# A change to a kernel

A Trainium2 kernel in Tile. Each change is traced through the code before it is run; then its result is given, and at the end why.

## The reference

~~~python
import jax, jax.numpy as jnp
from jax import lax
import numpy as np
D_MODEL = 2048
BATCH = 1
SEQ = 256
DEPTH = 2
N_MEM = 256
NUM_MIXERS = 2
N_A = (DEPTH + 1) // 2
N_B = DEPTH // 2
MIX_WIDTH = (3 * D_MODEL) // 4
XA_HEADS = 4
XA_WIDTH = D_MODEL - MIX_WIDTH
XA_DIM = XA_WIDTH // XA_HEADS
HGRN_HEAD_DIM = 128
HGRN_HEADS = MIX_WIDTH // HGRN_HEAD_DIM
GLA_HEADS = 4
GLA_KEY_WIDTH = MIX_WIDTH // 2
GLA_DK = GLA_KEY_WIDTH // GLA_HEADS
GLA_DV = MIX_WIDTH // GLA_HEADS
GLA_GATE_RANK = 16
GLA_GATE_NORMALIZER = 16.0
CHUNK = 64
D_FF = ((8 * D_MODEL // 3 + 255) // 256) * 256
EPS = 1e-6
HGRN_IN = 4 * MIX_WIDTH + XA_WIDTH
GLA_IN = 2 * GLA_KEY_WIDTH + 2 * MIX_WIDTH + GLA_GATE_RANK + XA_WIDTH
kernel_name = "hgrn2_gla_interleaved_memxattn_trunk"
def _rmsnorm(x, gain):
    xf = x.astype(jnp.float32)
    y = xf * lax.rsqrt(jnp.mean(xf * xf, axis=-1, keepdims=True) + EPS)
    return (y * gain.astype(jnp.float32)).astype(x.dtype)
def _split_heads(t, n_heads):
    return t.reshape(t.shape[:-1] + (n_heads, t.shape[-1] // n_heads))
def _chunk_gated_linear_attention(q, k, v, log_a):
    b, t, h, dk = q.shape
    dv = v.shape[-1]
    n = t // CHUNK
    def to_chunks(u):
        return u.reshape(b, n, CHUNK, h, u.shape[-1]).transpose(1, 0, 3, 2, 4)
    mask = jnp.tril(jnp.ones((CHUNK, CHUNK), dtype=bool))
    def step(state, inp):
        qc, kc, vc, gc = inp
        cum = jnp.cumsum(gc, axis=2)
        inter = jnp.einsum('bhtd,bhde->bhte', qc * jnp.exp(cum), state)
        diff = cum[:, :, :, None, :] - cum[:, :, None, :, :]
        decay = jnp.exp(jnp.where(mask[:, :, None], diff, -jnp.inf))
        scores = jnp.einsum('bhtd,bhsd,bhtsd->bhts', qc, kc, decay)
        intra = jnp.einsum('bhts,bhse->bhte', scores, vc)
        last = cum[:, :, -1, :]
        new_state = jnp.exp(last)[..., None] * state + jnp.einsum(
            'bhsd,bhse->bhde', kc * jnp.exp(last[:, :, None, :] - cum), vc)
        return new_state, inter + intra
    s0 = jnp.zeros((b, h, dk, dv), jnp.float32)
    _, out = lax.scan(step, s0, (to_chunks(q), to_chunks(k), to_chunks(v), to_chunks(log_a)))
    return out.transpose(1, 0, 3, 2, 4).reshape(b, t, h, dv)
def _gated_head_norm(o, gain, gate_raw, n_heads):
    of = o * lax.rsqrt(jnp.mean(o * o, axis=-1, keepdims=True) + EPS) * gain.astype(jnp.float32)
    gate = jax.nn.silu(_split_heads(gate_raw.astype(jnp.float32), n_heads))
    y = of * gate
    return y.reshape(y.shape[:2] + (n_heads * y.shape[-1],))
def _hgrn2_mixer(hn, w_in, lb, onorm):
    f32 = jnp.float32
    proj = hn @ w_in
    q, f, i, g, xq = jnp.split(proj, [MIX_WIDTH, 2 * MIX_WIDTH, 3 * MIX_WIDTH, 4 * MIX_WIDTH], axis=-1)
    f = lb + (1.0 - lb) * jax.nn.sigmoid(f.astype(f32))
    log_f = jnp.log(f)
    k = 1.0 - f
    q = jax.nn.silu(q.astype(f32))
    o = _chunk_gated_linear_attention(
        _split_heads(q, HGRN_HEADS), _split_heads(k, HGRN_HEADS),
        _split_heads(i.astype(f32), HGRN_HEADS), _split_heads(log_f, HGRN_HEADS))
    y = _gated_head_norm(o, onorm, g, HGRN_HEADS)
    return y.astype(hn.dtype), xq
def _gla_mixer(hn, w_in, w_gk, b_gk, onorm):
    f32 = jnp.float32
    proj = hn @ w_in
    kw, w, r = GLA_KEY_WIDTH, MIX_WIDTH, GLA_GATE_RANK
    q, k, v, g, gk_low, xq = jnp.split(
        proj, [kw, 2 * kw, 2 * kw + w, 2 * kw + 2 * w, 2 * kw + 2 * w + r], axis=-1)
    log_a = jax.nn.log_sigmoid((gk_low @ w_gk + b_gk).astype(f32)) / GLA_GATE_NORMALIZER
    q = q.astype(f32) * (GLA_DK ** -0.5)
    o = _chunk_gated_linear_attention(
        _split_heads(q, GLA_HEADS), _split_heads(k.astype(f32), GLA_HEADS),
        _split_heads(v.astype(f32), GLA_HEADS), _split_heads(log_a, GLA_HEADS))
    y = _gated_head_norm(o, onorm, g, GLA_HEADS)
    return y.astype(hn.dtype), xq
def _memory_attention(xq, mem_n, w_kv):
    f32 = jnp.float32
    k, v = jnp.split(mem_n @ w_kv, 2, axis=-1)
    q = _split_heads(xq, XA_HEADS).astype(f32)
    k = _split_heads(k, XA_HEADS).astype(f32)
    v = _split_heads(v, XA_HEADS).astype(f32)
    s = jnp.einsum('bthd,bmhd->bhtm', q, k) * (XA_DIM ** -0.5)
    p = jax.nn.softmax(s, axis=-1)
    o = jnp.einsum('bhtm,bmhd->bthd', p, v)
    return o.reshape(o.shape[:2] + (XA_WIDTH,)).astype(xq.dtype)
def setup_inputs(seed: int = 0) -> dict:
    key = jax.random.key(seed)
    ks = jax.random.split(key, 20)
    f32 = jnp.float32
    def nrm(k, shape, scale):
        return jax.random.normal(k, shape, f32) * scale
    def gain(k, shape):
        return 1.0 + 0.02 * jax.random.normal(k, shape, f32)
    return {
        "x": jax.random.normal(ks[0], (BATCH, SEQ, D_MODEL), f32),
        "mem": jax.random.normal(ks[1], (BATCH, N_MEM, D_MODEL), f32),
        "norm_mix": gain(ks[2], (DEPTH, D_MODEL)),
        "norm_ffn": gain(ks[3], (DEPTH, D_MODEL)),
        "norm_mem": gain(ks[4], (D_MODEL,)),
        "norm_final": gain(ks[5], (D_MODEL,)),
        "hgrn_w_in": nrm(ks[6], (N_A, D_MODEL, HGRN_IN), D_MODEL ** -0.5),
        "hgrn_lb_logits": nrm(ks[7], (N_A, MIX_WIDTH), 0.5),
        "hgrn_onorm": gain(ks[8], (N_A, HGRN_HEAD_DIM)),
        "gla_w_in": nrm(ks[9], (N_B, D_MODEL, GLA_IN), D_MODEL ** -0.5),
        "gla_w_gk": nrm(ks[10], (N_B, GLA_GATE_RANK, GLA_KEY_WIDTH), GLA_GATE_RANK ** -0.5),
        "gla_b_gk": nrm(ks[11], (N_B, GLA_KEY_WIDTH), 0.01),
        "gla_onorm": gain(ks[12], (N_B, GLA_DV)),
        "w_mem_kv": nrm(ks[13], (DEPTH, D_MODEL, 2 * XA_WIDTH), D_MODEL ** -0.5),
        "w_out": nrm(ks[14], (DEPTH, D_MODEL, D_MODEL), D_MODEL ** -0.5),
        "w_gate_up": nrm(ks[15], (DEPTH, D_MODEL, 2 * D_FF), D_MODEL ** -0.5),
        "w_down": nrm(ks[16], (DEPTH, D_FF, D_MODEL), D_FF ** -0.5),
    }
def reference(x, mem, norm_mix, norm_ffn, norm_mem, norm_final,
              hgrn_w_in, hgrn_lb_logits, hgrn_onorm,
              gla_w_in, gla_w_gk, gla_b_gk, gla_onorm,
              w_mem_kv, w_out, w_gate_up, w_down):
    mem_n = _rmsnorm(mem, norm_mem)
    cs = jnp.cumsum(jax.nn.softmax(hgrn_lb_logits.astype(jnp.float32), axis=0), axis=0)
    lbs = cs - cs[0:1]
    h = x
    for layer in range(DEPTH):
        hn = _rmsnorm(h, norm_mix[layer])
        j = layer // NUM_MIXERS
        if layer % NUM_MIXERS == 0:
            y, xq = _hgrn2_mixer(hn, hgrn_w_in[j], lbs[j], hgrn_onorm[j])
        else:
            y, xq = _gla_mixer(hn, gla_w_in[j], gla_w_gk[j], gla_b_gk[j], gla_onorm[j])
        xa = _memory_attention(xq, mem_n, w_mem_kv[layer])
        h = h + jnp.concatenate([y, xa], axis=-1) @ w_out[layer]
        hn = _rmsnorm(h, norm_ffn[layer])
        gate, up = jnp.split(hn @ w_gate_up[layer], 2, axis=-1)
        h = h + (jax.nn.silu(gate) * up) @ w_down[layer]
    return _rmsnorm(h, norm_final)
_drawn_inputs = setup_inputs
def setup_inputs(seed=0):
    import zlib
    import numpy as np
    out = dict(_drawn_inputs(seed))
    spreads = {}
    factors = {'norm_ffn': 2.727,
     'norm_mem': 8.0,
     'norm_final': 7.528,
     'hgrn_onorm': 4.132,
     'gla_b_gk': 25.355,
     'gla_onorm': 40.937}
    for name, (base, spread) in spreads.items():
        noise = np.random.default_rng([zlib.crc32(name.encode()), seed]).standard_normal(out[name].shape)
        drawn = base * np.exp(spread * noise) if base else spread * noise
        out[name] = __import__('jax').numpy.asarray(drawn.astype(out[name].dtype))
    for name, factor in factors.items():
        out[name] = (out[name] * factor).astype(out[name].dtype)
    return out
~~~

## The kernel

This version passes the check below. Parts that the changes do not touch are left out, as marked.

~~~python
from contextlib import ExitStack
import numpy as np
import concourse.bass as bass
import concourse.tile as tile
from concourse import mybir
from concourse._compat import with_exitstack
F32 = mybir.dt.float32
F32R = mybir.dt.float32r
BF16 = mybir.dt.bfloat16
U8 = mybir.dt.uint8
AF = mybir.ActivationFunctionType
ALU = mybir.AluOpType
AX = mybir.AxisListType
P = 128
T = 256
NT = T // P
D = 2048
KT = D // P
NQ = KT // 4
MIX = 1536
XA = 512
XH = 4
DFF = 5632
GR = 16
DK = 192
DV = 384
EPS = 1e-6
LEVELS = (1, 2, 4, 8, 16, 32, 64)
@with_exitstack
def trunk_kernel(ctx: ExitStack, tc: tile.TileContext, x, mem, norm_mix, norm_ffn, norm_mem,
                 norm_final, hgrn_w_in, hgrn_lb_logits, hgrn_onorm, gla_w_in, gla_w_gk,
                 gla_b_gk, gla_onorm, w_mem_kv, w_out, w_gate_up, w_down, c_ident, c_mask, out):
    nc = tc.nc
    const = ctx.enter_context(tc.tile_pool(name="const", bufs=1))
    wts = ctx.enter_context(tc.tile_pool(name="wts", bufs=1))
    away = ctx.enter_context(tc.tile_pool(name="away", bufs=1, space=bass.MemoryType.DRAM))
    opp = ctx.enter_context(tc.tile_pool(name="opp", bufs=8))
    work = ctx.enter_context(tc.tile_pool(name="work", bufs=1))
    small = ctx.enter_context(tc.tile_pool(name="small", bufs=4))
    psum = ctx.enter_context(tc.tile_pool(name="psum", bufs=8, space=bass.MemoryType.PSUM))
    def bank(name):
        return psum.tile([P, 512], F32, tag="bank", name=name)
    mm_ps = aux_ps = bank
    ident = const.tile([P, P], F32, name="ident")
    nc.scalar.dma_start(out=ident, in_=c_ident)
    mem_v = mem[0].rearrange("(t p) d -> p t d", p=P)
# ... lines 47 to 55 stand in the diff
    prow = work.tile([P, P], F32, tag="scx", name="prow")
    nc.gpsimd.memset(prow, 0.0)
    h = const.tile([P, NT, D], F32, name="h")
    mask = const.tile([P, len(LEVELS) + 1, 64], U8, name="mask")
    mhalf = const.tile([P, 32], F32, name="mhalf")
# ... lines 61 to 66 stand in the diff
    g_mix = [pv[:, 0:16], pv[:, 16:32]]
    g_ffn = [pv[:, 32:48], pv[:, 48:64]]
    g_mem = gm
    g_ho = pv[:, 76:77]
    b_gk = [pv[:, 77:81], pv[:, 81:85]]
    g_go = pv[:, 85:88]
    lbt = const.tile([P, 4, 12], F32, name="lbt")
    lb = lbt[:, 2, :]
    oml = lbt[:, 3, :]
    def load_x(i):
        x_v = x[0].rearrange("(t p) d -> p t d", p=P)
        nc.sync.dma_start(out=h[:, :, i * 512:(i + 1) * 512], in_=x_v[:, :, i * 512:(i + 1) * 512])
    def load_params():
        rows = (
            (0, norm_mix.rearrange("l (k p) -> (l k) p", p=P)),
            (32, norm_ffn.rearrange("l (k p) -> (l k) p", p=P)),
            (64, hgrn_lb_logits[0].rearrange("(k p) -> k p", p=P)),
            (76, hgrn_onorm),
            (85, gla_onorm[0].rearrange("(k p) -> k p", p=P)),
        )
        for r0, src in rows:
            nc.sync.dma_start(out=prow[r0:r0 + src.shape[0], :], in_=src)
        bgk = gla_b_gk[0].rearrange("(h c) -> h c", c=DK)
        nc.sync.dma_start(out=prow[77:81, :], in_=bgk[:, 0:P])
        nc.sync.dma_start(out=prow[81:85, 0:DK - P], in_=bgk[:, P:DK])
        maskf = work.tile([P, len(LEVELS) + 1, 64], F32, tag="Q", name="maskf")
        nc.sync.dma_start(out=maskf, in_=c_mask)
        pp = aux_ps("pp")
        nc.tensor.transpose(out=pp[:, 0:P], in_=prow, identity=ident)
        nc.vector.tensor_copy(pv, pp[:, 0:P])
        nc.gpsimd.tensor_copy(mask, maskf)
        lg = pv[:, 64:76]
        nc.vector.tensor_tensor(out=lbt[:, 0, :], in0=lg, in1=lg, op=ALU.subtract)
        nc.scalar.activation(out=lbt[:, 1, :], in_=lbt[:, 0, :], func=AF.Exp)
        nc.vector.reciprocal(out=lbt[:, 2, :], in_=lbt[:, 1, :])
        nc.vector.tensor_tensor(out=lbt[:, 1, :], in0=lbt[:, 1, :], in1=lbt[:, 2, :], op=ALU.mult)
        nc.vector.tensor_tensor(out=lb, in0=lbt[:, 1, :], in1=lbt[:, 1, :], op=ALU.subtract)
        nc.vector.tensor_scalar(out=oml, in0=lb, scalar1=-1.0, scalar2=1.0, op0=ALU.mult, op1=ALU.add)
    class Engine:
        kept = False
        def __init__(self, engine):
            self.engine = engine
            self.last = self.hold = None
        def __getattr__(self, name):
            func = getattr(self.engine, name)
            def issue(*args, **kwargs):
                ins = func(*args, **kwargs)
                if Engine.kept:
                    tc.keep_in_program_order(ins)
                elif self.hold:
                    tc.add_manual_dep(ins.ins, self.hold, mybir.DependencyInfo(
                        mybir.DependencyClass.NoSync, mybir.DependencyReason.DATA), reason="held")
                self.hold, self.last = None, ins.ins.name
                return ins
            return issue
    pe, ve, ac = Engine(nc.tensor), Engine(nc.vector), Engine(nc.scalar)
    def here():
        return [(e, e.last) for e in (ve, ac)]
    def held(behind, func, *args):
        for e, last in behind:
            e.hold = last
        return func(*args)
    waiting = []
    def due(key, work):
        waiting.append((key, len(waiting), work))
        waiting.sort(key=lambda w: w[0])
    def mark(key):
        while waiting and waiting[0][0] <= key:
            waiting.pop(0)[2]()
    def rstd(ss, n, dim, name):
        v = small.tile([P, 8], F32, tag="rv", name=f"{name}_v")
        r = small.tile([P, 8], F32, tag="rr", name=f"{name}_r")
        ve.tensor_scalar(out=v[:, 0:n], in0=ss, scalar1=1.0 / dim, scalar2=EPS, op0=ALU.mult, op1=ALU.add)
        nc.gpsimd.tensor_tensor(out=r[:, 0:n], in0=v[:, 0:n], in1=mhalf[:, 0:n], op=ALU.pow)
        return r
    def square_sum(src, acc, name):
        junk = work.tile([P, 512], BF16, tag="junk", name=f"junk_{name}")
        ac.activation(out=junk[:, 0:src.shape[1]], in_=src, func=AF.Square, accum_out=acc)
    class Quad:
        def __init__(self, tag, name):
# ... lines 147 to 191 left out
    def new_raw():
        i = n_w[0]
        n_w[0] += 1
        return i, wts.tile([P, 4, 512], F32, tag="raw", name=f"raw{i}", bufs=3)
# ... lines 196 to 207 left out
    def weights(w, k0, nk, c0, n):
        i, raw = new_raw()
        m = 1 if i == 0 else nk
        for j in range(0, nk, m):
            nc.sync.dma_start(out=raw[:, j:j + m, 0:n],
                              in_=w[(k0 + j) * P:(k0 + j + m) * P, c0:c0 + n].rearrange("(k p) c -> p k c", p=P))
        return [p for k in range(0, nk, 2) for p in split(raw[:, k:k + 2, 0:n], f"{i}_{k}", 1 if i == 0 else 2)]
    def project(quads, order, w, c0, n, name, parts=None, prep=None, by_tile=None, onto=None, key=None):
        parts = parts or [(0, n)]
        ps = [[mm_ps(f"{name}_{i}_{t}") for t in range(NT)] for i in range(len(parts))]
        if by_tile is None:
            groups = [([qi], range(NT)) for qi in range(len(order))]
        else:
            groups = [(range(len(order)), [t]) for t in range(NT)]
        got = {}
        for qis, ts in groups:
            for qi in qis:
                q = order[qi]
                if prep:
                    prep(q)
                if qi not in got:
                    got[qi] = weights(w, 4 * q, 4, c0, n)
                    if key is not None:
                        mark(key + qi)
                    if onto and qi == 0:
                        for t in range(NT):
                            ac.copy(out=ps[0][t], in_=onto(t))
                for k, (hi, lo) in enumerate(got[qi]):
                    if key is None and (k == 2 or (k == 0 and qi > 0)):
                        step()
                    first = qi == 0 and k == 0 and not onto
                    last = qi == len(order) - 1 and k == 3
                    for t in ts:
                        xh, xl = quads[q].x(k, t)
                        for i, (o, m) in enumerate(parts):
                            acc = ps[i][t][:, 0:m]
                            free = dict(skip_group_check=True) if onto else {}
                            pe.matmul(acc, xh, hi[:, o:o + m], start=first, stop=False, **free)
                            pe.matmul(acc, xh, lo[:, o:o + m], start=False, stop=False, **free)
                            pe.matmul(acc, xl, hi[:, o:o + m], start=False, stop=last, **free)
            if by_tile is not None:
                by_tile(ts[0], ps[0][ts[0]])
        return ps if len(parts) > 1 else ps[0]
    PAIRS = "SSOSSOSB"
    HOMES = (("hq", "hq"),) * 4 + (("F", "K"), ("T", "sc"), ("Q", None), ("v", "gate"))
    FACTORS = {"S": ("x10", "x00", "x01", "x11", "s", "d0", "u", "z"), "O": ("x10", "x00", "x01", "x11", "d0", "d1"),
               "B": ("x10", "x00", "x01", "x11", "s", "d0", "u", "z", "d1")}
    class Forms:
        def __init__(self, p, name):
            self.kind = PAIRS[p]
            self.names = FACTORS[self.kind]
            n = len(self.names)
            th, tl = HOMES[p]
            if tl is None:
                both = work.tile([P, 2, n, P], F32R, tag=th, name=f"{name}hl")
                self.h, self.l = both[:, 0], both[:, 1]
            else:
                pool = opp if th == "hq" else work
                self.h = pool.tile([P, n, P], F32R, tag=th, name=f"{name}h")
                self.l = pool.tile([P, n, P], F32R, tag=tl, name=f"{name}l")
            self.name = name
        def get(self, name):
            i = self.names.index(name)
            return self.h[:, i, :], self.l[:, i, :]
        def put(self, ps, gains):
            g = work.tile([P, 8, P], F32, tag="stg", name=f"{self.name}g", bufs=2)
            for k in range(2):
                ac.activation(out=g[:, 2 * k:2 * k + 2, :], in_=ps[:, 2 * k * P:(2 * k + 2) * P].rearrange(
                    "p (a t) -> p a t", t=P), func=AF.Copy, scale=gains[k])
            tt = ve.tensor_tensor
            def parts(i, j, n):
                ac.copy(out=self.h[:, i:i + n, :], in_=g[:, j:j + n, :])
                tt(out=self.l[:, i:i + n, :], in0=g[:, j:j + n, :], in1=self.h[:, i:i + n, :].bitcast(F32), op=ALU.subtract)
            if self.kind == "O":
                tt(out=g[:, 4:6, :], in0=g[:, 1:3, :], in1=g[:, 0:4:3, :], op=ALU.subtract)
                parts(0, 0, 6)
                return
            ve.scalar_tensor_tensor(out=g[:, 4, :], in0=g[:, 0, :], scalar=-1.0, in1=g[:, 3, :],
                                           op0=ALU.mult, op1=ALU.subtract)
            tt(out=g[:, 5, :], in0=g[:, 1, :], in1=g[:, 0, :], op=ALU.subtract)
            tt(out=g[:, 6, :], in0=g[:, 3, :], in1=g[:, 5, :], op=ALU.subtract)
            tt(out=g[:, 7, :], in0=g[:, 2, :], in1=g[:, 6, :], op=ALU.subtract)
            parts(0, 0, 8)
            if self.kind == "B":
                tt(out=g[:, 4, :], in0=g[:, 2, :], in1=g[:, 3, :], op=ALU.subtract)
                parts(8, 4, 1)
    TIMES = {"S": (1,) * 7, "O": (0, 2, 2, 2, 2, 0, 0), "H": (0, 2, 2, 2, 1, 0, 1)}
    def load_pair(raw, w, p, c0, c1, n):
# ... lines 296 to 301 stand in the diff
                              in_=w[2 * p * P:(2 * p + 2) * P, c:c + n].rearrange("(k p) c -> p k c", p=P))
    def seven(i, raw, between=None):
        n = raw.shape[2]
        tt = ve.tensor_tensor
        b00, = split(raw[:, 0:1, :], f"{i}a")
        b11, b10 = split(raw[:, 2:4, :], f"{i}b")
        if between:
            between()
        tt(out=raw[:, 0:2, :], in0=raw[:, 0:4:2, :], in1=raw[:, 1:2, :].broadcast_to([P, 2, n]), op=ALU.subtract)
        tt(out=raw[:, 2, :], in0=raw[:, 2, :], in1=raw[:, 0, :], op=ALU.add)
        tt(out=raw[:, 3, :], in0=raw[:, 3, :], in1=raw[:, 2, :], op=ALU.subtract)
        t5, t7 = split(raw[:, 0:2, :], f"{i}c")
        t6, t4 = split(raw[:, 2:4, :], f"{i}d")
        return {1: ("x00", b00), 2: ("x01", b10), 3: ("z", b11), 4: ("x11", t4), 5: ("s", t5), 6: ("u", t6), 7: ("d0", t7)}
    def further(g):
        tt = ve.tensor_tensor
        ve.scalar_tensor_tensor(out=g[:, 4, :], in0=g[:, 1, :], scalar=-1.0, in1=g[:, 3, :], op0=ALU.mult, op1=ALU.subtract)
        tt(out=g[:, 5, :], in0=g[:, 0, :], in1=g[:, 1, :], op=ALU.subtract)
        tt(out=g[:, 6, :], in0=g[:, 3, :], in1=g[:, 5, :], op=ALU.subtract)
        tt(out=g[:, 7, :], in0=g[:, 2, :], in1=g[:, 6, :], op=ALU.subtract)
    class Pair:
        MORE = ("s", "d0", "u", "z")
        def __init__(self, name, more):
            self.main = opp.tile([P, 2, 4, P], F32R, tag="hq", name=f"{name}x")
            self.more = opp.tile([P, 2, 4, P], F32R, tag="tq", name=f"{name}m") if more else None
            self.name = name
        def x(self, k, t):
            return self.main[:, 0, 2 * k + t, :], self.main[:, 1, 2 * k + t, :]
        def get(self, name):
            if name in self.MORE:
                i = self.MORE.index(name)
                return self.more[:, 0, i, :], self.more[:, 1, i, :]
            return self.x(int(name[2]), int(name[1]))
        def put(self, ps, gains):
            v = ps.rearrange("p (a t) -> p a t", t=P)
            if self.more is None:
                for k in range(2):
                    a = slice(2 * k, 2 * k + 2)
                    ac.activation(out=self.main[:, 0, a, :], in_=v[:, a, :], func=AF.Copy, scale=gains[k])
                    ve.scalar_tensor_tensor(out=self.main[:, 1, a, :], in0=v[:, a, :], scalar=gains[k],
                                                   in1=self.main[:, 0, a, :].bitcast(F32), op0=ALU.mult, op1=ALU.subtract)
                return
            g = work.tile([P, 8, P], F32, tag="stg", name=f"{self.name}g", bufs=2)
            for k in range(2):
                a = slice(2 * k, 2 * k + 2)
                ac.activation(out=g[:, a, :], in_=v[:, a, :], func=AF.Copy, scale=gains[k])
            further(g)
            for part, j in ((self.main, 0), (self.more, 4)):
                ac.copy(out=part[:, 0], in_=g[:, j:j + 4, :])
                ve.tensor_tensor(out=part[:, 1], in0=g[:, j:j + 4, :], in1=part[:, 0].bitcast(F32), op=ALU.subtract)
    class Pairs:
        def __init__(self, a, b):
            self.pairs = a, b
        def x(self, k, t):
            return self.pairs[k // 2].x(k % 2, t)
    class More:
        def __init__(self, quad, j, tag, name):
            self.x = lambda k, t: quad.x(2 * j + k, t)
            a = slice(2 * j, 2 * j + 2)
            g = work.tile([P, 8, P], F32, tag="stg", name=f"{name}g", bufs=2)
            ve.tensor_tensor(out=g[:, 0:4, :], in0=quad.h[:, a, :].bitcast(F32).rearrange("p k (t c) -> p (k t) c", c=P),
                             in1=quad.l[:, a, :].bitcast(F32).rearrange("p k (t c) -> p (k t) c", c=P), op=ALU.add)
            further(g)
            self.more = (opp if tag == "hq" else work).tile([P, 2, 4, P], F32R, tag=tag, name=f"{name}m")
            ac.copy(out=self.more[:, 0], in_=g[:, 4:8, :])
            ve.tensor_tensor(out=self.more[:, 1], in0=g[:, 4:8, :], in1=self.more[:, 0].bitcast(F32), op=ALU.subtract)
        def get(self, name):
            if name in Pair.MORE:
                i = Pair.MORE.index(name)
                return self.more[:, 0, i, :], self.more[:, 1, i, :]
            return self.x(int(name[2]), int(name[1]))
    class Half:
        def __init__(self, quads, p):
            self.x = lambda k, t: quads[p // 2].x(p % 2 * 2 + k, t)
    def project_two(pairs, plan, w, c0, c1, n, name, give, view=lambda ps: ps, onto=None, prep=None, behind=None,
                    base=0):
        ps, out = {}, []
        if any(c.isdigit() for c in plan):
            order, plan = [base + int(c) for c in plan[::2]], plan[1::2]
        else:
            sevens, plains = iter(range(len(PAIRS))), iter(range(plan.count("S"), len(PAIRS)))
            order = [next(sevens if c == "S" else plains) for c in plan]
        left = {b: plan.count("S") * (b < 8) + 2 * plan.count("-") * (b in (2, 3, 4, 8)) for b in range(1, 9)}
        def product(b, left_factor, right):
            first = b not in ps
            if first:
                ps[b] = bank(f"{name}p{b}")
            left[b] -= 1
            (xh, xl), (hi, lo) = left_factor, right
            acc = ps[b][:, 0:n]
            pe.matmul(acc, xh, hi, start=first, stop=False)
            pe.matmul(acc, xh, lo, start=False, stop=False)
            pe.matmul(acc, xl, hi, start=False, stop=left[b] == 0)
        def add(to, b, other):
            ve.tensor_tensor(out=to, in0=view(ps[b][:, 0:n]), in1=other, op=ALU.add)
        def early():
            l, r = give()
            out.extend((l(0), l(1), r(0), r(1)))
            s0, s1, e1, e0 = out
            ac.copy(out=s0, in_=view(ps[1][:, 0:n]))
            add(e1, 6, s0)
            add(s1, 7, e1)
            add(e0, 5, s1)
            add(e1, 5, e1)
            if onto:
                for to, part in zip(onto, out):
# ... lines 408 to 418 stand in the diff
                    product(b, pairs[p].get(todo[b][0]), todo[b][1])
                if last and at == len(plan) - 1:
                    early()
# ... lines 422 to 428 stand in the diff
                early()
            for k, (lf, rt) in enumerate(((b00, b01), (b10, b11))):
                step()
                for b, t, right_factor in ((2, 0, lf), (4, 1, lf), (8, 1, rt), (3, 0, rt)):
                    if b == 8 and len(pending) > MANY:
                        step()
                    product(b, pairs[p].x(k, t), right_factor)
        for to, b in zip(out, (2, 4, 3, 8)):
            add(to, b, to)
    def project_halves(forms, kinds, w, c0, c1, name, key, keep):
        left = {b: sum(TIMES[kind][b - 1] for kind in kinds) for b in range(1, 8)}
        ps = {}
        def product(b, left_factor, right):
            first = b not in ps
            if first:
                ps[b] = bank(f"{name}p{b}")
            left[b] -= 1
            (xh, xl), (hi, lo) = left_factor, right
            pe.matmul(ps[b], xh, hi, start=first, stop=False)
            pe.matmul(ps[b], xh, lo, start=False, stop=False)
            pe.matmul(ps[b], xl, hi, start=False, stop=left[b] == 0)
        for p, kind in enumerate(kinds):
            Engine.kept = keep <= p
            i, raw = new_raw()
            load_pair(raw, w, p, c0, c1, 512)
            x = forms[p].get
            last = p == len(PAIRS) - 1
            if kind == "S":
                todo = seven(i, raw, lambda: mark(key + p))
                for b in (1, 2, 6, 7, 5, 4, 3) if last else (1, 3, 2, 5, 7, 6, 4):
                    product(b, x(todo[b][0]), todo[b][1])
            else:
                b00, b01 = split(raw[:, 0:2, :], f"{i}a")
                mark(key + p)
                b11, b10 = split(raw[:, 2:4, :], f"{i}b")
                todo = [[(2, "x00", b00), (5, "x10", b01), (4, "x10", b00), (3, "d0", b01)]]
                if kind == "O":
                    todo.append([(2, "x01", b10), (5, "x11", b11), (4, "x11", b10), (3, "d1", b11)])
                else:
                    ve.tensor_tensor(out=raw[:, 3, :], in0=raw[:, 3, :], in1=raw[:, 2, :], op=ALU.subtract)
                    e1, = split(raw[:, 3:4, :], f"{i}c")
                    todo.append([(2, "x01", b10), (3, "x01", b11), (7, "x11", b11), (4, "x11", e1)])
                todo = [m for ms in zip(*todo) for m in ms] if last else todo[0] + todo[1]
                for b, f, right in todo:
                    product(b, x(f), right)
            step()
        return ps
    SEVEN = 3
    MANY = 12
    def h_quad(hq, q, gain, ss, name, queue=later, sevens=SEVEN):
        for t in range(NT):
            square_sum(h[:, t, q * 512:(q + 1) * 512], ss[:, t, q:q + 1], f"{name}{q}{t}")
        def turn():
            both = []
            for p in (2 * q, 2 * q + 1):
                both.append(Pair(f"{name}{p}", p < sevens))
                ps = transposes([lambda t, c=(2 * p + k) * P: h[:, t, c:c + P] for k in range(2)], f"tp_{name}{p}")
                both[-1].put(ps, [gain[:, 2 * p + k:2 * p + k + 1] for k in range(2)])
            hq[q] = Pairs(*both)
            hq.setdefault("pairs", {}).update({2 * q: both[0], 2 * q + 1: both[1]})
        queue(turn)
    def h_forms(forms, n, gain, ss, name):
        for t in range(NT):
            square_sum(h[:, t, n * 512:(n + 1) * 512], ss[:, t, n:n + 1], f"{name}{n}{t}")
        def turn(p):
            forms[p] = Forms(p, f"{name}{p}")
            ps = aux_ps(f"tp_{name}{p}")
            turns(ps, [h[:, t, (2 * p + k) * P:(2 * p + k + 1) * P] for t, k in ((1, 0), (0, 0), (0, 1), (1, 1))])
            forms[p].put(ps, [gain[:, 2 * p + k:2 * p + k + 1] for k in range(2)])
        later(lambda: turn(2 * n), lambda: turn(2 * n + 1))
    def h_scale(ss, name):
        red = small.tile([P, NT], F32, tag="hred", name=f"{name}_red")
        ve.reduce_sum(out=red, in_=ss, axis=AX.X)
        return rstd(red, NT, D, name)
    def new_ss(name):
        return small.tile([P, NT, NQ], F32, tag="hss", name=name)
    def add_h(ps, c0, n):
        for t in range(NT):
            hs = h[:, t, c0:c0 + n]
            ve.tensor_tensor(out=hs, in0=ps[t][:, 0:n], in1=hs, op=ALU.add)
# ... lines 509 to 516 left out
    def prep_mem(at):
# ... lines 518 to 520 left out
        if q not in seen:
            if q > 0:
                load_mem(q)
            memq[q] = make_quad(Quad("tq", f"mem{q}"), lambda k, t: mtok[q][:, t, k * P:(k + 1) * P],
# ... lines 525 to 530 left out
    def mem_scale():
        mss = small.tile([P, NT, 4], F32, tag="mss", name="mss", bufs=1)
        for q in range(NQ):
            for t in range(NT):
                square_sum(mtok[q][:, t, :], mss[:, t, q:q + 1], f"m{q}{t}")
# ... lines 536 to 564 left out
    def attention(l, ps, r, yq):
        xs = work.tile([P, NT, XA], F32, tag="stg", name=f"xs{l}", bufs=2)
        for t in range(NT):
            for c0, src in ps[t]:
                ac.activation(out=xs[:, t, c0:c0 + src.shape[1]], in_=src, func=AF.Copy, scale=r[:, t:t + 1])
# ... lines 570 to 705 left out
    def hgrn_group(w, g, hq, r, yq):
        st = {}
        def stages(plan, *what):
            dst = []
            def give():
                for c0, name, func in what:
# ... lines 712 to 716 left out
            for d, (c0, name, func) in zip(dst, what):
# ... lines 718 to 876 left out
    def ffn(l, forms, r, after, tail=None):
# ... lines 878 to 957 left out
    for l in range(2):
# ... lines 959 to 990 left out
        else:
# ... lines 992 to 1004 left out
            def tail(t, ps):
# ... lines 1006 to 1011 left out
                for c0, c1 in ((0, 512), (1024, 1536), (512, 1024), (1536, D)):
                    hs = h[:, t, c0:c1]
                    if c0 == 1024:
                        ac.activation(out=hs, in_=hs, func=AF.Copy, scale=r[:, 0:1])
                    elif c1 < D:
# ... lines 1017 to 1020 left out
                    (nc.scalar if c0 >= 1024 else nc.sync).dma_start(out=out_v[:, t, c0:c1], in_=hs)
# ... lines 1022 to 1052 left out
~~~

## The check

Each version is built for the chip and then run in the instruction-level simulator with its race detector on. The run must end, and the outputs must be finite and agree with the reference within bounds. A version can fail by a data race, a semaphore race, a deadlock, NaN or inf, wrong values, a read of memory that it has not written, or a refusal by the build. The simulator fills memory that was never written with NaN and refuses most reads of bytes that still belong to an earlier tile. Tile gives a tile its slot at its first write; tiles of one tag take their slots in the order in which the code first writes them, while other ready work may be reordered; a deadlock over slots is found when the kernel is built.

## Change 1, to the kernel above

~~~diff
--- before.py
+++ after.py
@@ -47,9 +47,9 @@
     mtok = []
     for q, tg in enumerate(("F", "K", "Q", "sc")):
         mtok.append(work.tile([P, NT, 512], F32, tag=tg, name=f"mtok{q}"))
-    def load_mem(q):
-        nc.sync.dma_start(out=mtok[q], in_=mem_v[:, :, q * 512:(q + 1) * 512])
-    load_mem(0)
+    def load_mem(q, c0=0, c1=512):
+        nc.sync.dma_start(out=mtok[q][:, :, c0:c1], in_=mem_v[:, :, q * 512 + c0:q * 512 + c1])
+    load_mem(0, 0, 256)
     mrow = work.tile([P, P], F32, tag="T", name="mrow")
     nc.gpsimd.memset(mrow, 0.0)
     nc.sync.dma_start(out=mrow[0:KT, :], in_=norm_mem.rearrange("(k p) -> k p", p=P))
@@ -61,6 +61,8 @@
     nc.vector.memset(mhalf, -0.5)
     gm = const.tile([P, KT], F32, name="gm")
     pm = aux_ps("pm")
+    for i in range(8):
+        nc.tensor.matmul(pm[:, P:2 * P], prow, prow, start=True, stop=True)
     nc.tensor.transpose(out=pm[:, 0:P], in_=mrow, identity=ident)
     nc.vector.tensor_copy(gm, pm[:, 0:KT])
     pv = const.tile([P, P], F32, name="pv")
@@ -296,6 +298,8 @@
         if n_w[0] == 1:
             for k, j, c in ((0, 0, c0), (0, 1, c1), (1, 3, c0), (1, 2, c1)):
                 nc.sync.dma_start(out=raw[:, j, 0:n], in_=w[(2 * p + k) * P:(2 * p + k + 1) * P, c:c + n])
+                if k == 0 and c == c1:
+                    load_mem(0, 256, 512)
             return
         for j, c in ((slice(0, 4, 3), c0), (slice(1, 3), c1)):
             nc.sync.dma_start(out=raw[:, j, 0:n],
@@ -408,11 +412,14 @@
                     ve.tensor_tensor(out=to, in0=to, in1=part, op=ALU.add)
                 out[:] = onto
         for at, (p, kind) in enumerate(zip(order, plan)):
+            i, raw = new_raw()
+            if i == 0:
+                load_pair(raw, w, p, c0, c1, n)
             if prep:
                 prep(at)
-            i, raw = new_raw()
+            if i > 0:
+                load_pair(raw, w, p, c0, c1, n)
             if kind == "S":
-                load_pair(raw, w, p, c0, c1, n)
                 todo = held(behind, seven, i, raw[:, :, 0:n]) if behind else seven(i, raw[:, :, 0:n])
                 last = at == plan.rindex("S")
                 for b in (1, 6, 7, 5, 2, 4, 3) if last else (3, 2, 1, 5, 7, 6, 4):
@@ -422,7 +429,6 @@
                 elif len(pending) > MANY:
                     step()
                 continue
-            load_pair(raw, w, p, c0, c1, n)
             b00, b01 = split(raw[:, 0:2, 0:n], f"{i}a", 2 if i else 1)
             b11, b10 = split(raw[:, 2:4, 0:n], f"{i}b")
             if at > 0 and at == plan.rindex("S") + 1:
~~~

### Trace

1. The diff in order.
- `load_mem` gains `c0, c1`. The first call moves only columns 0 to 256 of `mtok[0]` (tag "F", `[P, 2, 512]` F32).
- Eight matmuls are added, reading `prow` twice (tag "scx", `[P, P]` F32) and writing `pm[:, P:2 * P]` in one PSUM bank, ahead of the `mrow` transpose into `pm[:, 0:P]`.
- `load_pair`, on the first raw only, issues `load_mem(0, 256, 512)` after its second weight DMA.
- `project_two` takes `new_raw()` before `prep(at)`. For `i == 0` it loads before `prep`, otherwise after it. The two later `load_pair` calls are removed.
- No explicit semaphore is touched. Raw shapes and pool sizes stay the same.

2. Bytes of the split load. The first call writes `mtok[0][:, :, 0:256]` from `mem_v[:, :, 0:256]`. The second writes `mtok[0][:, :, 256:512]` from `mem_v[:, :, 256:512]`. Each is 128 by 2 by 256 on both sides. Together they cover 0 to 512 with no gap or overlap. For q = 1, 2, 3 the printed `if q > 0: load_mem(q)` takes the defaults 0 and 512, which give `q * 512` to `q * 512 + 512`, the old range. Source and destination sizes match.

3. Does the second half run exactly once? `new_raw` reads `i = n_w[0]` and then increments, so after the first call `i` is 0 and `n_w[0]` is 1. In `load_pair` the tuples are (0,0,c0), (0,1,c1), (1,3,c0), (1,2,c1). The condition `k == 0 and c == c1` is false, true, false, false when c0 and c1 differ. That gives one call, between weight DMAs two and three. The next raw has `n_w[0] == 2` and takes the other branch, so nothing repeats. If c0 equalled c1 it would load the same bytes twice, which is harmless in value.

4. Could the first raw come from `weights`, so that the second half is never loaded? `weights` also has an `i == 0` case, so the question is real. Its caller `project` calls `prep(q)`, while `project_two` calls `prep(at)`, and the memory helper is `prep_mem(at)`. The memory projection is therefore a `project_two` user. Memory is loaded at the top of the kernel, and q = 0 alone is left out of the loads inside `prep_mem`, so it is the front of the program. The actual call is among the left-out lines. The printed signature and the `n_w[0] == 1` branch of `load_pair` both point to `project_two`, and nothing printed contradicts that. A small residue remains here.

5. Who reads the upper half before it is written? The readers are `make_quad(... mtok[q][:, t, k * P:(k + 1) * P] ...)` in `prep_mem` and `square_sum(mtok[q][:, t, :], ...)` in `mem_scale`. With k = 2 and k = 3 the first reads columns 256 to 512. At `at == 0` the new order is `new_raw`, `load_pair` (which holds the second load), then `prep(0)`. In program order the write comes before the read, and Tile derives the wait from the tile's accesses. Had `prep` stayed ahead, the k = 2 reader would have met unwritten bytes; the hoist under `if i == 0` is the line that prevents this. `mem_scale` reads all four `mtok` tiles, including those loaded only inside `prep_mem`, so it belongs after the preps. Its call is left out.

6. Can two DMAs to one tile let a reader through early? Each is tracked as a separate write to the tile, and a reader depends on each write whose columns it reads. The Trainium skill's DMA page says that queue order does not order completion, and that only the full semaphore count does. Tile generates those waits. The two writes touch disjoint columns, so their mutual order does not matter.

7. Slots of tag "raw", `bufs=3`. Could taking `raw` before `prep` reorder or deadlock them? A slot is given at first write. For `i > 0` that write is `load_pair`, still after `prep` and before any split, as before. For `i == 0` the write moves ahead of `prep(0)` with three free slots, so it waits on nothing. Trips at 0: load, prep, split. Trips at 1 and at the last: prep, load, split. Each raw is loaded exactly once: the `if i == 0` and `if i > 0` arms are exclusive, and both old calls are gone. The plain branch (`kind` not "S") also finds its raw filled, because the load now stands above the kind test. Callers without `prep` see no change.

8. Slots of tag "F". `mtok[0]` is first written by `load_mem(0, 0, 256)` at the top, ahead of later "F" users such as `Forms`. The second write comes inside the first weight load, long before that tile's last read, so it extends no lifetime past its readers. The sync queue gets this DMA with no slot to wait for, so no cycle forms. The Q-tag pair, `maskf` and `mtok[2]`, keeps its order, since neither load moves relative to the other.

9. Added matmuls: operands. `prow` is written over its whole `[P, P]` by `nc.gpsimd.memset(prow, 0.0)`, which is traced before them, so nothing unwritten is read. Stationary is 128 by 128 and moving 128 by 128, output `[128, 128]` F32, 512 bytes of one bank. F32 in SBUF is already used as a PE operand by the transposes. Later `load_params` writes `prow` rows by DMA. That is a write after the matmuls' reads, and Tile records it as a dependency.

10. Added matmuls: PSUM. Does a zero written to `pm[:, P:2 * P]` spoil the transpose? Columns 128 to 256 are disjoint from 0 to 128. The Trainium skill's PSUM page says a `first_mm` matmul clears written bits over the bank but not data. Each added product is a complete start-and-stop group, and so is the transpose, so nothing open is damaged. Two TensorE writes land in issue order. The vector copy reads only `pm[:, 0:KT]`, columns 0 to 16, after the transpose; no engine meets the bank beside a PE write, because Tile serialises that pair. Zero products are finite and never read.

11. Names. `for i in range(8)` binds an outer `i`, but `load_x(i)`, `new_raw` and the class methods shown bind their own. `load_mem` is visible inside `load_pair` as a closure. No wrong binding is found.

12. Weighing. The riskiest new access is the read of `mtok[0]` columns 256 to 512 in `prep_mem`. It is closed by `if i == 0: load_pair(...)` standing before `prep(at)`. The remaining doubt is the left-out call that makes the first raw. The forecast is that the build accepts the kernel and the values stay unchanged.

Verdict before the run: it passes the check (chance of passing: 90 in 100).

### Result

The version passed the check.

## Why change 1 passed

A near version produced NaN or inf:

~~~text
NonfiniteError: tp_mem0h_1071_118 has 32768 nan elements, 100%
~~~

From that version to this one:

~~~diff
--- before.py
+++ after.py
@@ -413,9 +413,12 @@
                 out[:] = onto
         for at, (p, kind) in enumerate(zip(order, plan)):
+            i, raw = new_raw()
+            if i == 0:
+                load_pair(raw, w, p, c0, c1, n)
             if prep:
                 prep(at)
-            i, raw = new_raw()
+            if i > 0:
+                load_pair(raw, w, p, c0, c1, n)
             if kind == "S":
-                load_pair(raw, w, p, c0, c1, n)
                 todo = held(behind, seven, i, raw[:, :, 0:n]) if behind else seven(i, raw[:, :, 0:n])
                 last = at == plan.rindex("S")
@@ -427,5 +430,4 @@
                     step()
                 continue
-            load_pair(raw, w, p, c0, c1, n)
             b00, b01 = split(raw[:, 0:2, 0:n], f"{i}a", 2 if i else 1)
             b11, b10 = split(raw[:, 2:4, 0:n], f"{i}b")
~~~

The riskiest access is the read of `mtok[0]` columns 256 to 512 while the memory quad is built in `prep_mem`. After the change only `load_mem(0, 256, 512)` inside `load_pair` fills them, and only when `n_w[0] == 1`. The passing version keeps the write first: `if i == 0: load_pair(raw, w, p, c0, c1, n)` stands ahead of `prep(at)`.

The near version called `prep(at)` before `new_raw()` and `load_pair`. The transposes for `mem0` were therefore traced before the DMA that fills half of their source. Tile derives a wait only from a write already traced, so the read found the simulator's NaN fill. The message names `tp_mem0h_1071_118` with 32768 nan elements, 100%. That count equals 128 × 256, which is half of the late load's 128 × 2 × 256 = 65536 elements. Which part of columns 256 to 512 (k = 2 and 3) it covers cannot be told, since the lines of the quad builder are left out.

The differing lines move the load of the first raw ahead of `prep`; every later raw is still loaded after it. They also move `new_raw()` ahead of `prep` on every trip, but that call writes nothing and so takes no slot. The deciding rule, that a tile's producer must stand before its reader in program order, comes from the code and the NaN fill, confirmed by the message.

The trace in hindsight. Step 5 decided it: it followed columns 256 to 512 from the second DMA to the reader and named the version with `prep` ahead as the broken one, which the message bears out.

Step 8 says "neither load moves relative to the other", yet the q = 0 load was split and the first weight load moved; for the Q tag it names, the order does hold. 

Step 4 rested on the left-out call that makes the first raw, and step 5 on the left-out call of `mem_scale`. The result settles both: the second half was loaded before every read. The run also shows finite values after the eight added matmuls; it says nothing about timing on a chip.

To carry over. When part of a tile's load moves into a helper that runs later, check that the helper's call stands in program order before the first reader of those columns, on the very first trip of the loop.
